# A change to a kernel

A Trainium2 kernel in raw Bass. Each change is traced through the code before it is run; then its result is given, and at the end why.

## The inputs

From the reference program:

~~~python
D_MODEL = 2048
BATCH = 1
SEQ = 256
DEPTH = 2
Q_BLOCK = 128
ROPE_THETA = 500000.0
ROPE_FRACTION_DENOM = 4
NORM_EPS = 1e-6
A_HEADS = 4
A_QK_DIM = 64
A_V_DIM = 128
B_HEADS = 4
B_HEAD_DIM = 128
IDX_HEADS = 8
IDX_DIM = 64
IDX_TOPK_MAX = 256
C_HEADS = 8
C_NOPE_DIM = 128
C_ROPE_DIM = 64
C_QK_DIM = C_NOPE_DIM + C_ROPE_DIM
C_V_DIM = 128
C_KV_RANK = 512
N_BRANCHES = 3
A_OUT = A_HEADS * A_V_DIM
B_OUT = B_HEADS * B_HEAD_DIM
C_OUT = C_HEADS * C_V_DIM
MIX_WIDTH = A_OUT + B_OUT + C_OUT
IN_WIDTHS = (
    A_HEADS * 2 * A_QK_DIM,
    A_HEADS * 2 * A_QK_DIM,
    A_OUT,
    B_HEADS * B_HEAD_DIM,
    B_HEAD_DIM,
    B_HEAD_DIM,
    IDX_HEADS * IDX_DIM,
    IDX_DIM,
    IDX_HEADS,
    C_HEADS * C_QK_DIM,
    C_KV_RANK,
    C_ROPE_DIM,
    N_BRANCHES * D_MODEL,
)
IN_WIDTH = sum(IN_WIDTHS)
D_FF = ((8 * D_MODEL + 3 * 256 - 1) // (3 * 256)) * 256
kernel_name = 'hybrid_gated_diff_dsa_mla_block'
_drawn_inputs = setup_inputs
def setup_inputs(seed: int = 0) -> dict:
    key = jax.random.key(seed)
    ks = jax.random.split(key, 20)
    def nrm(k, shape, scale):
        return jax.random.normal(k, shape, jnp.float32) * scale
    def gain(k, n):
        return 1.0 + 0.02 * jax.random.normal(k, (DEPTH, n), jnp.float32)
    return {
        'x': nrm(ks[0], (BATCH, SEQ, D_MODEL), 1.0),
        'attn_norm': gain(ks[1], D_MODEL),
        'w_in': nrm(ks[2], (DEPTH, D_MODEL, IN_WIDTH), D_MODEL ** -0.5),
        'a_q_norm': gain(ks[3], A_QK_DIM),
        'a_k_norm': gain(ks[4], A_QK_DIM),
        'a_lambda': nrm(ks[5], (DEPTH, 4, A_QK_DIM), 0.1),
        'a_sub_norm': gain(ks[6], A_V_DIM),
        'b_q_norm': gain(ks[7], B_HEAD_DIM),
        'b_k_norm': gain(ks[8], B_HEAD_DIM),
        'idx_k_norm': gain(ks[9], IDX_DIM),
        'c_q_norm': gain(ks[10], C_QK_DIM),
        'c_kv_norm': gain(ks[11], C_KV_RANK),
        'w_kv_b': nrm(ks[12], (DEPTH, C_KV_RANK, C_HEADS * (C_NOPE_DIM + C_V_DIM)), C_KV_RANK ** -0.5),
        'c_k_norm': gain(ks[13], C_QK_DIM),
        'w_branch': nrm(ks[14], (DEPTH, MIX_WIDTH, D_MODEL), MIX_WIDTH ** -0.5),
        'w_out': nrm(ks[15], (DEPTH, D_MODEL, D_MODEL), D_MODEL ** -0.5),
        'ffn_norm': gain(ks[16], D_MODEL),
        'w_gate_up': nrm(ks[17], (DEPTH, D_MODEL, 2 * D_FF), D_MODEL ** -0.5),
        'w_down': nrm(ks[18], (DEPTH, D_FF, D_MODEL), D_FF ** -0.5),
    }
def setup_inputs(seed=0):
    import zlib
    import numpy as np
    out = dict(_drawn_inputs(seed))
    spreads = {}
    factors = {'attn_norm': 3.419,
     'a_q_norm': 8.0,
     'a_k_norm': 8.0,
     'a_sub_norm': 7.711,
     'b_q_norm': 8.0,
     'b_k_norm': 8.0,
     'idx_k_norm': 6.831,
     'c_q_norm': 8.0,
     'c_kv_norm': 8.0,
     'c_k_norm': 8.0,
     'ffn_norm': 2.701}
    for name, (base, spread) in spreads.items():
        noise = np.random.default_rng([zlib.crc32(name.encode()), seed]).standard_normal(out[name].shape)
        drawn = base * np.exp(spread * noise) if base else spread * noise
        out[name] = __import__('jax').numpy.asarray(drawn.astype(out[name].dtype))
    for name, factor in factors.items():
        out[name] = (out[name] * factor).astype(out[name].dtype)
    return out
~~~

## The kernel

This version passes the check below. Parts that the changes do not touch are left out, as marked.

~~~python
import math
from contextlib import ExitStack, contextmanager
import numpy as np
import concourse.bass as bass
from concourse import mybir
from concourse.alu_op_type import AluOpType as ALU
F32 = mybir.dt.float32
F32R = mybir.dt.float32r
ACT = mybir.ActivationFunctionType
AX = mybir.AxisListType.X
ds = bass.ds
P = 128
SEQ, D, DEPTH = 256, 2048, 2
NT = SEQ // P
KT = D // P
A_HEADS, A_QK, A_V = 4, 64, 128
B_HEADS, B_DIM = 4, 128
I_HEADS, I_DIM = 8, 64
C_HEADS, C_NOPE, C_ROPE, C_V, C_RANK = 8, 128, 64, 128, 512
# ... lines 20 to 23 left out
D_FF = ((8 * D + 3 * 256 - 1) // (3 * 256)) * 256
W_COLS = [2 * A_HEADS * A_QK, 2 * A_HEADS * A_QK, A_HEADS * A_V, B_HEADS * B_DIM, B_DIM, B_DIM,
          I_HEADS * I_DIM, I_DIM, I_HEADS, C_HEADS * C_QK, C_RANK, C_ROPE]
AQ, AK, AV, BQ, BK, BV, IQ, IK, IW, CQ, CKV, CKR, GATES = [sum(W_COLS[:n]) for n in range(len(W_COLS) + 1)]
N = 512
KU = 2
RING = 4
UB = 8
PC = GATES // 10
PROJ1, PROJ2 = 6, 4
NG = 3 * D // N
NC = D // N
NF = D_FF // N
B_A = PROJ1 + PROJ2
B_KV = B_A + A_HEADS
B_C = B_KV + 1
B_BR = B_C + C_HEADS
B_OUT = B_BR + NC
B_FF = B_OUT + NC
B_DN = B_FF + 2 * NF
BLOCKS = B_DN + NF
assert PC * 10 == GATES and PC <= N and C_HEADS + A_HEADS == NG and NF % 2 == 1
G_A, G_KV, G_C, ACT_GROUPS = B_A, B_A + A_HEADS, B_A + A_HEADS + NC, B_A + NG + NC
# ... lines 47 to 52 stand in the diff
TAKEN = float(np.float32(-3.4e38))
ROT = {"a": A_QK // 4, "b": B_DIM // 4, "c": C_ROPE}
ROPE_AT = {"a": 0, "b": 2 * ROT["a"], "c": 2 * (ROT["a"] + ROT["b"])}
ROPE_W = 2 * sum(ROT.values())
GAINS = [("a_q_norm", A_QK), ("a_q_norm", A_QK), ("a_k_norm", A_QK), ("a_k_norm", A_QK), ("a_sub_norm", A_V),
         ("b_q_norm", B_DIM), ("b_k_norm", B_DIM), ("idx_k_norm", I_DIM), ("c_q_norm", C_QK), ("c_k_norm", C_QK)]
GA, _, _, _, GSUB, GBQ, GBK, GIK, GCQ, GCK, G_W = [sum(w for _, w in GAINS[:n]) for n in range(len(GAINS) + 1)]
# ... lines 60 to 68 left out
class Steps:
    def __init__(self, eng, sem, mark):
        self.eng, self.sem, self.mark, self.base, self.n = eng, sem, mark, 0, 0
    def hold(self):
        self.eng.sem_inc(self.mark, 1)
    def __call__(self, ins, wait=True):
# ... lines 75 to 79 left out
    def turn(self, i, count, stride):
        base, n = self.base, self.n
        self.base, self.n = base + n + i * stride, 0
        yield
        assert 0 < self.n < stride, (self.n, stride)
        self.eng.sem_inc(self.sem, stride - self.n)
        self.base, self.n = base, n + count * stride
def hybrid_trunk(nc, x, attn_norm, w_in, a_q_norm, a_k_norm, a_lambda, a_sub_norm, b_q_norm, b_k_norm,
                 idx_k_norm, c_q_norm, c_kv_norm, w_kv_b, c_k_norm, w_branch, w_out, ffn_norm,
                 w_gate_up, w_down, rope_tab, out):
    gain_of = dict(a_q_norm=a_q_norm, a_k_norm=a_k_norm, a_sub_norm=a_sub_norm, b_q_norm=b_q_norm,
                   b_k_norm=b_k_norm, idx_k_norm=idx_k_norm, c_q_norm=c_q_norm, c_k_norm=c_k_norm)
    gate_store = nc.dram_tensor("gate_store", (DEPTH * NG, P, NT * N), F32, kind="Internal").ap()
    with ExitStack() as ctx:
# ... lines 94 to 97 left out
        acc = ctx.enter_context(nc.psum_tensor("acc", [P, 8, 512], F32))
        xs = sb("xs", [P, NT, D])
        opa = [sb("opa_hi", [P, KT, SEQ], F32R), sb("opa_lo", [P, KT, SEQ], F32R)]
        opb = [sb("opb_hi", [P, KT, SEQ], F32R), sb("opb_lo", [P, KT, SEQ], F32R)]
        raw = sb("w_raw", [P, RING, KU, N])
        w_hi = sb("w_hi", [P, RING, KU, N], F32R)
        w_lo = sb("w_lo", [P, RING, KU, N], F32R)
# ... lines 105 to 110 left out
        gains = sb("gains", [P, G_W])
# ... lines 112 to 115 left out
        stats = sb("stats", [P, 48])
# ... lines 117 to 119 left out
        root_sb = sb("root_sb", [P, 48])
# ... lines 121 to 129 left out
        proj = arena[:, 0:NT * GATES].rearrange("p (t n) -> p t n", t=NT)
# ... lines 131 to 135 left out
        hid_t = arena[:, 0:4 * NF * SEQ].rearrange("p (k s) -> p k s", k=4 * NF)
        lamb = small[:, 3840:4096].rearrange("p (f d) -> p f d", f=4)
# ... lines 138 to 155 left out
        raw_landed = [sem(f"raw_landed{s}") for s in range(RING)]
        hi_ready, unit_done = sem("hi_ready"), sem("unit_done")
        lo_ready = sem("lo_ready")
        act_emptied, dve_emptied = sem("act_emptied"), sem("dve_emptied")
        const_landed, gains_landed = sem("const_landed"), sem("gains_landed")
        stored = [sem(f"stored{j}") for j in range(NC)]
        x_ready = [sem(f"x_ready{j}") for j in range(NC)]
        rope_landed = sem("rope_landed")
        pool_const, gcol_t, gains_free = sem("pool_const"), sem("gcol_t"), sem("gains_free")
# ... lines 165 to 167 left out
        gnow_ready = sem("gnow_ready")
        x_t, x_hi, x_lo = sem("x_t"), sem("x_hi"), sem("x_lo")
# ... lines 170 to 175 left out
        head = {h: {n: sem(f"{h}_{n}") for n in ("staged", "qk_t", "qk_sb", "scored", "maxed", "exped", "p_ready",
# ... lines 177 to 180 left out
        sig_ready, h_t, h_sb, jit_hi, jit_lo = (sem("sig_ready"), sem("h_t"), sem("h_sb"), sem("jit_hi"), sem("jit_lo"))
        block = ctx.enter_context(nc.Block())
        def units(l, blk):
            return l * (BLOCKS * UB) + blk * UB
        def lo_count(n, m):
            return n + (m + 1 + RING)
        def bank(pair, t=None, n=N):
            return acc[:, 2 * pair:2 * pair + 2, 0:n] if t is None else acc[:, 2 * pair + t, 0:n]
        @block.sync
        def _(sp):
            def weights(w, k_units):
                return w.rearrange("l (u k p) n -> p (l u) k n", k=KU, p=P), k_units
            win, wkv, wbr, wout, wgu, wdn = (weights(w_in, UB), weights(w_kv_b, 2), weights(w_branch, UB),
                                             weights(w_out, UB), weights(w_gate_up, UB), weights(w_down, 2 * NF))
            def unit(n, m, w, l, u, col, width=N):
                slot = m % RING
# ... lines 197 to 236 stand in the diff
            for j in range(NC):
                sp.wait_ge(x_ready[j], 16 * (DEPTH + 1))
                sp.dma_start(out_rows[:, :, j * N:(j + 1) * N], xs[:, :, j * N:(j + 1) * N]).then_inc(stored[j], 16)
            for j in range(NC):
                sp.wait_ge(stored[j], 16)
        @block.gpsimd
        def _(pool):
            pool.memset(ident[:, :], 0.0).then_inc(pool_const, 1)
            pool.memset(causal[:, :], 0.0).then_inc(pool_const, 1)
            pool.memset(raw[:, :, :, PC:N], 0.0).then_inc(pool_const, 1)
            pool.sem_inc(lo_ready, RING)
            pool.wait_ge(pool_const, 3)
            pool.affine_select(out=ident[:, :], in_=ident[:, :], compare_op=ALU.not_equal, fill=1.0, base=0,
                               pattern=[[-1, P]], channel_multiplier=1).then_inc(pool_const, 1)
            for b in (0, 2):
                d = causal[:, b * P:(b + 1) * P]
                pool.affine_select(out=d, in_=d, compare_op=ALU.is_ge, fill=NEG, base=0,
                                   pattern=[[-1, P]], channel_multiplier=1).then_inc(pool_const, 1)
        @block.tensor
# ... lines 256 to 268 stand in the diff
                    if need:
                        need(m)
                    unit(n, m0 + m, op, KU * m, pair, m == 0, m == UB - 1, width)
                    if m in after:
                        after[m]()
            def rows_to_cols(b0, rows, tiles=4):
                for k in range(tiles):
                    for t in range(NT):
                        at = k * SEQ + t * P
                        mm = pe.transpose(acc[:, b0 + at // 512, at % 512:at % 512 + P],
                                          rows[:, t, k * P:(k + 1) * P], ident[:, :])
                return mm
            def scores(out, q, k, done):
                for j in range(len(q)):
                    pe.matmul(out[:, 0:P], q[j][:, 0:P], k[j][:, 0:P], start=(j == 0), stop=(j == len(q) - 1))
                for j in range(len(q)):
                    mm = pe.matmul(out[:, P:KEYS], q[j][:, P:SEQ], k[j], start=(j == 0), stop=(j == len(q) - 1))
                if done is not None:
                    mm.then_inc(done, 1)
            def probs_t(b, e, done):
                for j in range(3):
                    mm = pe.transpose(acc[:, b, j * P:(j + 1) * P], e[:, j * P:(j + 1) * P], ident[:, :])
                mm.then_inc(done, 1)
            def out_t(b, v, pt, done):
                pe.matmul(acc[:, b, 0:SEQ], v[:, 0], pt[:, 0:SEQ], start=True, stop=False)
                pe.matmul(acc[:, b, P:SEQ], v[:, 1], pt[:, SEQ:KEYS], start=False, stop=True).then_inc(done, 1)
            pe.wait_ge(pool_const, 6)
# ... lines 296 to 316 stand in the diff
                    h = l * PROJ2 + i * 2
                    for e in range(2):
                        pe.wait_ge(act_emptied, g + (e + 1))
                        last = i * 2 + e == PROJ2 - 1
                        def ckv_cols():
                            pe.wait_ge(act_emptied, l * ACT_GROUPS + (2 + PROJ1 + 2))
                            pe.wait_ge(i_sb, h + e)
                            rows_to_cols(4, proj[:, :, CKV:CKV + C_RANK]).then_inc(ckv_t, 1)
                        def pair_t():
# ... lines 326 to 328 left out
                            for t in range(NT):
                                pe.transpose(acc[:, 4, t * P:(t + 1) * P], bq_rows[:, t], ident[:, :])
                                pe.transpose(acc[:, 4, SEQ + t * P:SEQ + (t + 1) * P], ik_rows[:, t], ident[:, :])
                                mm = pe.transpose(acc[:, 5, t * P:(t + 1) * P], proj[:, t, BK:BK + P], ident[:, :])
                            mm.then_inc(i_t, 1)
# ... lines 334 to 341 left out
                with pe.Fori(0, A_HEADS // 2) as i:
# ... lines 343 to 345 left out
                    for e in range(2):
                        pe.wait_ge(act_emptied, g + (e + 1))
                        def a_t():
                            pe.wait_ge(A["staged"], h + (e + 1))
                            for m in range(2):
                                for t in range(NT):
                                    mm = pe.transpose(acc[:, 4, m * SEQ + t * P:m * SEQ + (t + 1) * P],
                                                      qk_rows[:, m, t], ident[:, :])
                            mm.then_inc(A["qk_t"], 1)
# ... lines 355 to 373 left out
                for j in range(NC):
                    pe.wait_ge(act_emptied, l * ACT_GROUPS + (G_KV + j + 1))
                    if j == NC - 1:
                        pe.wait_ge(A["o_out"], (l + 1) * A_HEADS + 1)
# ... lines 378 to 380 left out
                with pe.Fori(0, C_HEADS // 2) as i:
# ... lines 382 to 385 left out
                    for e in range(2):
                        pe.wait_ge(act_emptied, g + (e + 1))
                        def c_t():
# ... lines 389 to 392 left out
                            for b, rows in ((4, q_rows), (5, k_rows)):
                                for j in range(2):
                                    for t in range(NT):
                                        mm = pe.transpose(acc[0:half, b, j * SEQ + t * P:j * SEQ + (t + 1) * P],
# ... lines 397 to 410 left out
                        def b_t():
                            pe.wait_ge(B["staged"], hb + 1)
                            for t in range(NT):
                                mm = pe.transpose(acc[:, 5, t * P:(t + 1) * P], bq_rows[:, t], ident[:, :])
# ... lines 415 to 428 left out
                def branches(n, j, after):
                    for r, (pair, k0, us) in enumerate(((0, 4, (0, 1)), (3, 8, (2, 3, 4, 5)), (1, 0, (6, 7)))):
                        pe.wait_ge(dve_emptied, l * DVE_GROUPS + j * 3 + (r + 1))
                        if after is first_chunk:
                            if r == 0:
                                pe.wait_ge(act_emptied, l * ACT_GROUPS + (ACT_GROUPS - 1 + 2))
                                pe.wait_ge(B["o_out"], (l + 1) * B_HEADS + 1)
                            if r == 2:
                                pe.wait_ge(act_emptied, (l + 1) * ACT_GROUPS + 2)
                                pe.wait_ge(ao_lo, l + 1)
                            if r == 1:
                                pe.wait_ge(C["o_out"], (l + 1) * C_HEADS + 1)
# ... lines 441 to 444 left out
                def ao_cols():
                    pe.wait_ge(ao_rows, l + 1)
                    rows_to_cols(4, proj[:, :, 0:A_HEADS * A_V]).then_inc(ao_t, 1)
                first_chunk = {2: ao_cols}
                branches(units(l, B_BR), 0, first_chunk)
                with pe.Fori(1, NC) as j:
                    n = pe.snap(units(l, B_BR) + j * UB)
                    def merged_rolled():
                        pe.wait_ge(m_rows, l * NC + j)
                        pe.wait_ge(m_lo, l * NC + j)
                        rows_to_cols(4, nat).then_inc(m_t, 1)
                    branches(n, j, {1: merged_rolled})
                def x_cols(j):
                    pe.wait_ge(dve_emptied, l * DVE_GROUPS + (CREDIT + V_OUT + j + 1))
                    pe.wait_ge(x_lo, l * (2 * NC) + (NC + j))
                    rows_to_cols(4, xs[:, :, j * N:(j + 1) * N]).then_inc(x_t, 1)
                for j in range(NC):
                    pe.wait_ge(dve_emptied, l * DVE_GROUPS + (CREDIT + (V_OUT - 3 + j if j < 2 else V_OUT + j - 2) + 1))
                    def last_merged():
                        pe.wait_ge(m_rows, l * NC + NC)
                        pe.wait_ge(m_lo, l * NC + NC)
                        rows_to_cols(4, nat).then_inc(m_t, 1)
# ... lines 467 to 471 left out
                    def next_x():
# ... lines 473 to 476 left out
                def hidden_t(j):
                    pe.wait_ge(dve_emptied, l * DVE_GROUPS + (j * 2 + (CREDIT + V_FF + 2)))
                    pe.wait_ge(h_sb, l * NF + j + 1)
                    rows_to_cols(4, nat).then_inc(h_t, 1)
# ... lines 481 to 485 left out
                for e in range(2):
                    pe.wait_ge(dve_emptied, l * DVE_GROUPS + (CREDIT + V_FF + e - 1))
                    whole(units(l, B_FF), e * UB, opb, e, {1: lambda: x_cols(NC - 1)} if e == 0 else {}, N,
                          need_ff if e == 0 else None)
                with pe.Fori(1, NF) as j:
                    n = pe.snap(units(l, B_FF) + j * (2 * UB))
                    for e in range(2):
                        pe.wait_ge(dve_emptied, l * DVE_GROUPS + j * 2 + (CREDIT + V_FF + e - 1))
                        if e == 0:
                            whole(n, 0, opb, 0, {1: lambda: hidden_t(j - 1)})
                        else:
                            whole(n, UB, opb, 1, {})
                def down(n, m0, kk, value, first, last, after={}):
                    pe.wait_ge(jit_lo, value)
                    for c in range(NC):
                        if first and c < 2:
                            pe.wait_ge(dve_emptied, l * DVE_GROUPS + (CREDIT + V_DN + c - 1))
# ... lines 503 to 509 stand in the diff
                with pe.Fori(0, (NF - 3) // 2) as i:
# ... lines 511 to 518 stand in the diff
                return act.activation(out, in_, ACT.Copy, scale=scale)
            def hi(n, nq, m):
                s = m % RING
                act.wait_ge(raw_landed[s], nq + 16 * (m // RING + 1))
                act.wait_ge(unit_done, n + (m + 1))
                copy(w_hi[:, s], raw[:, s]).then_inc(hi_ready, 1)
            def through(n, nq, m0, after, units_=UB):
                for m in range(UB):
                    if m < units_:
                        hi(n, nq, m0 + m + RING)
                    if m in after:
                        after[m](n)
# ... lines 531 to 535 left out
            def done(n, m):
                act.wait_ge(unit_done, n + (RING + m + 1))
            def root(value, v, r):
                act.wait_ge(var_ready, value)
                act.activation(r, v, ACT.Sqrt).then_inc(root_ready, 1)
            def split_hi(value, t_sem, dst, b0, gain, h_sem):
                act.wait_ge(t_sem, value)
                src = acc[:, b0:b0 + 2, :].rearrange("p b (k s) -> p (b k) s", s=SEQ)
                if gain is None:
                    copy(dst, src).then_inc(h_sem, 1)
                    return
# ... lines 547 to 592 stand in the diff
                        through(n, nq, e * UB, {7: lambda n: leave_proj(n, e * UB + 7, e, i * (2 * PC) + e * PC)})
                root(l * ROOTS + 2, stats[:, 0:44], root_sb[:, 0:44])
                for i in range(PROJ2 // 2):
                    n, nq = bases(l, PROJ1 + i * 2)
                    h = l * PROJ2 + i * 2
                    for e in range(2):
                        def pair_sb(n):
                            act.wait_ge(i_t, h + (e + 1))
                            copy(q_t, acc[:, 4, :])
                            copy(bk_t[:, :], acc[:, 5, 0:SEQ]).then_inc(i_sb, 1)
# ... lines 603 to 614 left out
                def save_gate(n, m, e, value, chunk, saved):
# ... lines 616 to 619 left out
                    ins.then_inc(act_emptied, 1)
                    act.wait_ge(act_emptied, value)
# ... lines 622 to 631 left out
                with act.Fori(0, A_HEADS // 2) as i:
                    n, nq = bases(l, B_A, i, 2)
                    h = act.snap(l * A_HEADS + i * 2)
                    for e in range(2):
                        def a_qk_sb(n):
                            act.wait_ge(A["qk_t"], h + (e + 1))
                            copy(q_t, acc[:, 4, :]).then_inc(A["qk_sb"], 1)
                        def a_p_sb(n):
                            act.wait_ge(A["p_t"], h + (e + 1))
                            copy(p_t[:, 0], acc[:, 4, 0:KEYS]).then_inc(A["p_sb"], 1)
# ... lines 642 to 654 left out
                def leave_kv(m):
                    j = m // 2
                    done(n, m)
                    copy(kv_rows[:, :, j * N:(j + 1) * N], bank(j % 2)).then_inc(act_emptied, 1)
# ... lines 659 to 728 left out
                def load_c(n):
                    act.wait_ge(C["o_out"], (l + 1) * C_HEADS + 1)
# ... lines 731 to 765 left out
                def sigmoids(n, m, value):
                    done(n, m)
                    act.wait_ge(dve_emptied, value)
# ... lines 769 to 778 left out
                def first_sig(n):
                    act.wait_ge(rx_ready, l * 2 + 2)
                    sigmoids(n, UB - 1, l * DVE_GROUPS + (CREDIT + V_FF))
                through(n, nq, 0, {1: lambda n: x_hi_of(NC - 1), 4: first_ffn, 7: first_sig})
                through(n, nq, UB, {})
                with act.Fori(1, NF - 1) as j:
                    n, nq = bases(l, B_FF, j, 2)
                    through(n, nq, 0, {1: lambda n: hidden_sb(l * NF + j, j - 1),
                                       7: lambda n: sigmoids(n, UB - 1, l * DVE_GROUPS + j * 2 + (CREDIT + V_FF))})
# ... lines 788 to 794 stand in the diff
                n, nq = bases(l, B_DN - 1)
                through(n, nq, 0, {4: lambda n: jit(l * NF + 3, 1, 1)})
                n, nq = bases(l, B_DN)
                through(n, nq, 0, {1: lambda n: hidden_sb(l * NF + NF, NF - 1)})
                with act.Fori(0, (NF - 3) // 2) as i:
                    n, nq = bases(l, B_DN + 1, i, 2)
                    for e in range(2):
                        through(n, nq, e * UB, {1: lambda n: jit(l * NF + i * 2 + (e + 4), i * 2 + (e + 2), e)})
# ... lines 803 to 807 left out
        def _(dve):
            step = Steps(dve, dve_step, dve_mark)
            def wait(s, v):
                dve.wait_ge(s, v)
            def tt(out, a, b, op):
                return dve.tensor_tensor(out, a, b, op)
# ... lines 814 to 837 left out
            def reciprocal_roots(value, a, b, out, ready):
# ... lines 839 to 844 left out
                tt(out, y, z, ALU.mult).then_inc(ready, 1)
            def chunk_squares(j):
                v = tmp[:, 0:NT * N].rearrange("p (t n) -> p t n", t=NT)
                c = xs[:, :, j * N:(j + 1) * N]
                step(tt(v, c, c, ALU.mult))
                step(dve.tensor_reduce(xsq[:, :, j], v, AX, ALU.add))
            def row_factors(l, which, value):
                step(dve.tensor_reduce(stats[:, 0:NT], xsq[:, :, :], AX, ALU.add))
                mean(0, NT, D).then_inc(var_ready, 1)
                wait(var_ready, value)
                reciprocal_roots(value, 0, NT, rx[:, 2 * which:2 * which + 2], rx_ready)
                wait(rx_ready, l * 2 + which + 1)
            def split_lo(value, h_sem, hi_, lo_, b0, gain_, l_sem):
                wait(h_sem, value)
                src = acc[:, b0:b0 + 2, :].rearrange("p b (k s) -> p (b k) s", s=SEQ)
                if gain_ is None:
                    tt(lo_, src, hi_.bitcast(F32), ALU.subtract).then_inc(l_sem, 1)
# ... lines 862 to 866 left out
            def softmax_in(S, value, b0, maps, scale, mask):
                m0, m1 = maps[0], maps[-1] + 1
# ... lines 869 to 885 left out
            def lo(n, m):
                s = m % RING
                wait(hi_ready, n + (m + 1))
                tt(w_lo[:, s], raw[:, s], w_hi[:, s].bitcast(F32), ALU.subtract).then_inc(lo_ready, 1)
            def through(n, m0, after, units_=UB, before={}):
                for m in range(UB):
                    for f in before.get(m, ()):
                        f()
                    if m < units_:
                        lo(n, m0 + m + RING)
                    for f in after.get(m, ()):
                        f()
# ... lines 898 to 901 left out
            dve.sem_inc(dve_emptied, CREDIT)
            dve.sem_inc(gains_free, 1)
            dve.sem_inc(i_summed, 1)
            dve.sem_inc(head["a"]["o_out"], 1)
            dve.sem_inc(head["b"]["o_out"], 1)
            dve.sem_inc(head["c"]["o_out"], 1)
            dve.sem_inc(gate_saved, 16)
            wait(gcol_t, 1)
# ... lines 910 to 925 stand in the diff
                    dots = tmp[:, 0:2 * A_QK].rearrange("p (f d) -> p f d", f=2)
                    step(tt(dots, lamb[:, 0::2], lamb[:, 1::2], ALU.mult))
                    dve.tensor_reduce(lam[:, 0:2], dots, AX, ALU.add).then_inc(lam_dots, 1)
                    step(dve.tensor_scalar(gains[:, GSUB:GSUB + A_V], gains[:, GSUB:GSUB + A_V],
                                           laminit[:, ds(l, 1), 1:2].rearrange("p a b -> p (a b)"), None, ALU.mult))
                def projected(block):
                    wait(act_emptied, l * ACT_GROUPS + (2 + block + 1))
                s_a = stats[:, 0:32].rearrange("p (t h) -> p t h", t=NT)
# ... lines 934 to 943 stand in the diff
                    1: [lambda: projected_squares(BK, proj[:, :, BQ:BK], 4, stats[:, 34:42].rearrange("p (t h) -> p t h", t=NT)),
                        lambda: projected_squares(BV, proj[:, :, BK:BV], 1, stats[:, 42:44].rearrange("p (t h) -> p t h", t=NT))]})
                projected(PROJ1 - 1)
                squares(heads(proj[:, :, IK:IW], 1), stats[:, 32:34].rearrange("p (t h) -> p t h", t=NT))
                step(mean(0, 34, A_QK))
                mean(34, 44, B_DIM).then_inc(var_ready, 1)
                wait(var_ready, l * ROOTS + 2)
# ... lines 951 to 981 left out
                for i in range(PROJ2):
                    n = units(l, PROJ1 + i)
                    def stage_pair():
                        dve.tensor_copy(bq_rows, proj[:, :, ds(IQ + i * P, P)]).then_inc(i_staged, 1)
# ... lines 986 to 992 left out
                    def pair_sums():
                        wait(i_relu, l * PROJ2 + i + 1)
# ... lines 995 to 1002 left out
                        wait(i_summed, l * PROJ2 + i + 2)
# ... lines 1004 to 1081 left out
                with dve.Fori(0, C_HEADS // 2) as i, step.turn(i, C_HEADS // 2, 64):
# ... lines 1083 to 1097 left out
                    def out_lo(S, value, b, kt):
                        wait(S["o_hi"], value)
                        at = ds(kt, 1)
# ... lines 1101 to 1124 left out
                wait(var_ready, l * ROOTS + 4)
# ... lines 1126 to 1130 left out
                dve.sem_inc(gains_free, 1)
                dve.sem_inc(ao_rows, 1)
                m_ = nat[:, :, :]
                def merge_part(j, n, e0, r, piece):
                    pair, last = ((0, 1), (3, 5), (1, 7))[r]
                    wait(unit_done, n + (RING + last + 1))
                    wait(gate_open, l * (NC * 3) + j * 3 + (r + 1))
                    gate = gates[:, ds(piece, 1)].rearrange("p k (t n) -> p (k t) n", t=NT)
                    tt(t_row if r else m_, bank(pair), gate, ALU.mult).then_inc(dve_emptied, 1)
                    wait(dve_emptied, e0 + (CREDIT + r + 1))
                    if r == 1:
                        step(tt(m_, m_, t_row, ALU.add))
                    if r == 2:
                        tt(m_, m_, t_row, ALU.add).then_inc(m_rows, 1)
# ... lines 1145 to 1157 left out
                def x_chunk(j):
                    wait(unit_done, units(l, B_OUT + j) + (RING + UB))
                    c = slice(j * N, (j + 1) * N)
                    tt(xs[:, :, c], xs[:, :, c], bank(j % 2), ALU.add).then_inc(dve_emptied, 1)
                    wait(dve_emptied, l * DVE_GROUPS + (CREDIT + V_OUT + j + 1))
# ... lines 1163 to 1170 left out
                def gate_part(j):
                    wait(sig_ready, l * NF + j + 1)
# ... lines 1173 to 1177 left out
                    ins.then_inc(dve_emptied, 1)
                    wait(dve_emptied, l * DVE_GROUPS + j * 2 + (CREDIT + V_FF + 1))
                def up_part(j, n):
                    wait(unit_done, n + (RING + 2 * UB))
                    wait(h_sb, l * NF + j + 1)
                    for t in range(NT):
                        ins = dve.scalar_tensor_tensor(nat[:, t], bank(1, t), rx[:, 2 + t:3 + t], gg[:, t],
                                                       ALU.mult, ALU.mult)
                        if t == 0:
                            step(ins, False)
# ... lines 1188 to 1194 stand in the diff
                               4: [lambda: row_factors(l, 1, l * ROOTS + 5)]})
                through(n, UB, {1: [lambda: gate_part(0)], 7: [lambda: up_part(0, n)]})
                with dve.Fori(1, NF - 1) as j, step.turn(j - 1, NF - 2, 16):
                    n = dve.snap(units(l, B_FF) + j * (2 * UB))
                    through(n, 0, {})
                    through(n, UB, {1: [lambda: gate_part(j)], 7: [lambda: up_part(j, n)]})
                n = units(l, B_FF + 2 * (NF - 1))
                through(n, 0, {5: [lambda: jit(l * NF + 1, 0, 0)]})
                through(n, UB, {1: [lambda: gate_part(NF - 1)], 5: [lambda: jit(l * NF + 2, 1, 1)],
                                7: [lambda: up_part(NF - 1, n)]})
                through(units(l, B_DN), 0, {
                    3: [lambda: dve.tensor_copy(gnow[:, 0:KT], gcol[:, ds(l * KT + KT, KT)]).then_inc(gnow_ready, 1)]})
                with dve.Fori(0, (NF - 3) // 2) as i:
                    n = dve.snap(units(l, B_DN + 1) + i * (2 * UB))
# ... lines 1209 to 1221 stand in the diff
def kernel(**inputs):
    import numpy as _np
    import concourse.bacc as _bacc
    from concourse import mybir as _mybir
    from concourse.bass_utils import run_bass_kernel_spmd as _run
# ... lines 1227 to 1238 left out
~~~

## The check

Each version is built for the chip and then run in the instruction-level simulator with its race detector on. The run must end, and the outputs must be finite and agree with the reference within bounds. A version can fail by a data race, a semaphore race, a deadlock, NaN or inf, wrong values, a read of memory that it has not written, or a refusal by the build. The simulator fills memory that was never written with NaN and refuses most reads of bytes that still belong to an earlier tile. The race detector takes semaphore waits and drains, with what follows from them, as order. Queue order serves between TensorE's matmuls and transposes, except in the row-tile case below; on another engine it does not order a compute instruction's write after an earlier compute instruction's read, whatever the distance. It also counts as data races, when nothing orders them, two engines on one PSUM bank and 32-partition quadrant, reads included; two matmuls from different row tiles of one tiling mode into one bank and quadrant; and two Pool instructions in which different Q7 cores both read or both write the same 16 partitions, the cores being counted from each operand's start partition. A wait on an engine's compute instruction covers its earlier compute instructions. Most reads of SBUF or PSUM bytes last written under another tensor's name are refused, padding included.

## Change 1, to the kernel above

~~~diff
--- before.py
+++ after.py
@@ -47,6 +47,7 @@
 V_OUT, V_FF, V_DN, DVE_GROUPS = 3 * NC, 4 * NC, 4 * NC + 2 * NF, 5 * NC + 2 * NF
 CREDIT = 3
 ROOTS = 5
+JIT = KT // 2
 KEYS = 3 * P
 SEG = [(0, P), (P, 3 * P)]
 NEG = -3e38
@@ -197,40 +198,61 @@
                 sp.wait_ge(lo_ready, lo_count(n, m - RING))
                 view, per = w
                 sp.dma_start(raw[:, slot:slot + 1, :, 0:width],
-                             view[:, ds(l * per + u, 1), :, ds(col, width)]).then_inc(raw_landed[slot], 16)
-            with sp.Fori(0, DEPTH) as l:
-                with sp.Fori(0, PROJ1) as c:
-                    n = sp.snap(units(l, 0) + c * UB)
+                             view[:, l * per + u:l * per + u + 1, :, col:col + width]).then_inc(raw_landed[slot], 16)
+            def load_x(j):
+                sp.dma_start(xs[:, :, j * N:(j + 1) * N], x_rows[:, :, j * N:(j + 1) * N]).then_inc(x_ready[j], 16)
+            def load_gain(l, i):
+                at, (name, width) = sum(w for _, w in GAINS[:i]), GAINS[i]
+                sp.dma_start(gains[:, at:at + width],
+                             gain_of[name][l:l + 1, :].to_broadcast([P, width])).then_inc(gains_landed, 16)
+            def load_lambda(l):
+                sp.dma_start(lamb, a_lambda.rearrange("l f d -> l (f d)")[l:l + 1, :].to_broadcast([P, 4 * A_QK])
+                             .rearrange("p (f d) -> p f d", f=4)).then_inc(gains_landed, 16)
+            x_rows = x.rearrange("a (t p) n -> p (a t) n", p=P)
+            for l in range(DEPTH):
+                for m in range(UB):
+                    if l == 0 and m < NC:
+                        load_x(m)
+                    unit(units(l, 0), m, win, l, m, 0, PC)
+                sp.wait_ge(gains_free, l + 1)
+                for m in range(UB):
+                    unit(units(l, 1), m, win, l, m, PC, PC)
+                    for i in range(2 * m, min(2 * m + 2, len(GAINS))):
+                        load_gain(l, i)
+                    if m == UB - 1:
+                        load_lambda(l)
+                for c in range(2, PROJ1):
+                    n = units(l, 0) + c * UB
                     for m in range(UB):
                         unit(n, m, win, l, m, c * PC, PC)
-                with sp.Fori(0, PROJ2) as c:
-                    n = sp.snap(units(l, PROJ1) + c * UB)
+                for c in range(0, PROJ2):
+                    n = units(l, PROJ1) + c * UB
                     for m in range(UB):
                         unit(n, m, win, l, m, (PROJ1 + PROJ2 - 1) * PC - c * PC, PC)
-                with sp.Fori(0, A_HEADS) as c:
-                    n = sp.snap(units(l, B_A) + c * UB)
+                for c in range(0, A_HEADS):
+                    n = units(l, B_A) + c * UB
                     for m in range(UB):
                         unit(n, m, win, l, m, GATES + c * N)
                 for m in range(UB):
                     unit(units(l, B_KV), m, wkv, l, m % 2, (m // 2) * N)
-                with sp.Fori(0, C_HEADS) as c:
-                    n = sp.snap(units(l, B_C) + c * UB)
+                for c in range(0, C_HEADS):
+                    n = units(l, B_C) + c * UB
                     for m in range(UB):
                         unit(n, m, win, l, m, GATES + A_HEADS * N + c * N)
-                with sp.Fori(0, NC) as c:
-                    n = sp.snap(units(l, B_BR) + c * UB)
+                for c in range(0, NC):
+                    n = units(l, B_BR) + c * UB
                     for m, u in enumerate((2, 3, 4, 5, 6, 7, 0, 1)):
                         unit(n, m, wbr, l, u, c * N)
-                with sp.Fori(0, NC) as c:
-                    n = sp.snap(units(l, B_OUT) + c * UB)
+                for c in range(0, NC):
+                    n = units(l, B_OUT) + c * UB
                     for m in range(UB):
                         unit(n, m, wout, l, m, c * N)
-                with sp.Fori(0, NF) as c:
-                    n = sp.snap(units(l, B_FF) + c * (2 * UB))
+                for c in range(0, NF):
+                    n = units(l, B_FF) + c * (2 * UB)
                     for m in range(2 * UB):
                         unit(n, m, wgu, l, m % UB, c * N + (m // UB) * D_FF)
-                with sp.Fori(0, NF) as c:
-                    n = sp.snap(units(l, B_DN) + c * UB)
+                for c in range(0, NF):
+                    n = units(l, B_DN) + c * UB
                     for m in range(UB):
                         unit(n, m, wdn, l, c * 2 + m % 2, (m // 2) * N)
             out_rows = out.rearrange("a (t p) n -> p (a t) n", p=P)
@@ -256,13 +278,17 @@
         def _(pe):
             def unit(n, m, op, kt, pair, first, last, width=N):
                 s = m % RING
-                pe.wait_ge(lo_ready, lo_count(n, m))
-                passes = [(op[0], w_hi), (op[0], w_lo), (op[1], w_hi)]
+                pe.wait_ge(hi_ready, n + (m + 1))
                 for k in range(KU):
                     for t in range(NT):
-                        for j, (a, w) in enumerate(passes):
-                            mm = pe.matmul(bank(pair, t, width), a[:, kt + k, t * P:(t + 1) * P], w[:, s, k, 0:width],
-                                           start=(first and k == 0 and j == 0), stop=(last and k == KU - 1 and j == 2))
+                        for j in range(2):
+                            pe.matmul(bank(pair, t, width), op[j][:, kt + k, t * P:(t + 1) * P], w_hi[:, s, k, 0:width],
+                                      start=(first and k == 0 and j == 0), stop=False)
+                pe.wait_ge(lo_ready, lo_count(n, m))
+                for k in range(KU):
+                    for t in range(NT):
+                        mm = pe.matmul(bank(pair, t, width), op[0][:, kt + k, t * P:(t + 1) * P], w_lo[:, s, k, 0:width],
+                                       start=False, stop=(last and k == KU - 1))
                 mm.then_inc(unit_done, 1)
             def whole(n, m0, op, pair, after, width=N, need=None):
                 for m in range(UB):
@@ -296,21 +322,28 @@
             pe.wait_ge(const_landed, 16 * 3)
             pe.transpose(acc[:, 7, 0:72], small[0:72, 0:P], ident[0:72, 0:72]).then_inc(gcol_t, 1)
             pe.sem_inc(unit_done, RING)
-            with pe.Fori(0, DEPTH) as l:
-                for j in range(NC):
-                    pe.wait_ge(x_ready[j], l * 16 + 16)
-                    if j == NC - 1:
-                        pe.wait_ge(gnow_ready, 1)
-                    rows_to_cols(2 * j, xs[:, :, j * N:(j + 1) * N]).then_inc(x_t, 1)
+            def first_x_cols(l, j):
+                pe.wait_ge(x_ready[j], l * 16 + 16)
+                rows_to_cols(2 * j, xs[:, :, j * N:(j + 1) * N]).then_inc(x_t, 1)
+            for l in range(DEPTH):
                 def need_x(m):
                     if m % 2 == 0:
                         pe.wait_ge(x_lo, l * (2 * NC) + (m // 2 + 1))
-                with pe.Fori(0, PROJ1 // 2) as i:
+                if l == 0:
+                    first_x_cols(0, 0)
+                    first_x_cols(0, 1)
+                    pe.wait_ge(gnow_ready, 1)
+                rest = {0: lambda: first_x_cols(0, 2), 2: lambda: first_x_cols(0, 3)} if l == 0 else \
+                    {1: lambda: first_x_cols(l, 3)}
+                for e in range(2):
+                    pe.wait_ge(act_emptied, l * ACT_GROUPS + (e + 1))
+                    whole(units(l, 0), e * UB, opa, e, rest if e == 0 else {}, PC, need_x if e == 0 else None)
+                with pe.Fori(1, PROJ1 // 2) as i:
                     n = pe.snap(units(l, 0) + i * (2 * UB))
                     g = pe.snap(l * ACT_GROUPS + i * 2)
                     for e in range(2):
                         pe.wait_ge(act_emptied, g + (e + 1))
-                        whole(n, e * UB, opa, e, {}, PC, need_x)
+                        whole(n, e * UB, opa, e, {}, PC)
                 for i in range(PROJ2 // 2):
                     n = units(l, PROJ1 + i * 2)
                     g = l * ACT_GROUPS + PROJ1 + i * 2
@@ -503,7 +536,7 @@
                         if first and c == 2:
                             pe.wait_ge(h_sb, l * NF + (NF + 1))
                         for u in range(2):
-                            unit(n, m0 + 2 * c + u, opa, 4 * (kk % 2) + KU * u, c, first and u == 0, last and u == 1)
+                            unit(n, m0 + 2 * c + u, opa, JIT + 4 * (kk % 2) + KU * u, c, first and u == 0, last and u == 1)
                             if 2 * c + u in after:
                                 after[2 * c + u]()
                 down(units(l, B_DN), 0, 0, l * NF + 1, True, False, {1: lambda: hidden_t(NF - 1)})
@@ -511,8 +544,11 @@
                     n = pe.snap(units(l, B_DN + 1) + i * (2 * UB))
                     for e in range(2):
                         down(n, e * UB, 1 + e, l * NF + i * 2 + (e + 2), False, False)
+                next_x = {4: lambda: first_x_cols(l + 1, 0), 5: lambda: first_x_cols(l + 1, 1),
+                          7: lambda: first_x_cols(l + 1, 2)}
                 for e in range(2):
-                    down(units(l, BLOCKS - 2 + e), 0, 1 + e, l * NF + (NF - 1 + e), False, e == 1)
+                    down(units(l, BLOCKS - 2 + e), 0, 1 + e, l * NF + (NF - 1 + e), False, e == 1,
+                         next_x if e == 1 and l + 1 < DEPTH else {})
         @block.scalar
         def _(act):
             def copy(out, in_, scale=1.0):
@@ -547,46 +583,44 @@
                 for k in range(4):
                     ins = copy(dst[:, k], src[:, k], gain[:, k:k + 1])
                 ins.then_inc(h_sem, 1)
-            def load_gains(l):
-                at = 0
-                for name, width in GAINS:
-                    act.dma_start(gains[:, at:at + width],
-                                  gain_of[name][ds(l, 1), :].to_broadcast([P, width])).then_inc(gains_landed, 16)
-                    at += width
-                act.dma_start(lamb, a_lambda.rearrange("l f d -> l (f d)")[ds(l, 1), :].to_broadcast([P, 4 * A_QK])
-                              .rearrange("p (f d) -> p f d", f=4)).then_inc(gains_landed, 16)
             row = 0
             for g in (attn_norm, ffn_norm, c_kv_norm):
                 rows = g.rearrange("l (k p) -> (l k) p", p=P)
                 act.dma_start(small[row:row + rows.shape[0], 0:P], rows).then_inc(const_landed, 16)
                 row += rows.shape[0]
-            x_rows = x.rearrange("a (t p) n -> p (a t) n", p=P)
-            for j in range(NC):
-                act.dma_start(xs[:, :, j * N:(j + 1) * N], x_rows[:, :, j * N:(j + 1) * N]).then_inc(x_ready[j], 16)
             act.dma_start(rope_sb[:, :, :], rope_tab.rearrange("(t p) n -> p t n", p=P)).then_inc(rope_landed, 16)
             act.sem_inc(act_emptied, 2)
             act.wait_ge(pool_const, 6)
             act.sem_inc(m_lo, 1)
             act.sem_inc(h_sb, 1)
-            with act.Fori(0, DEPTH) as l:
+            for l in range(DEPTH):
                 n, nq = bases(l, 0)
-                for j in range(NC):
-                    hi(n, nq, j)
-                    if j == 0:
-                        act.wait_ge(gnow_ready, l + 1)
+                def first_x_hi(j):
                     split_hi(l * (2 * NC) + (j + 1), x_t, opa[0][:, 4 * j:4 * j + 4], 2 * j,
                              gnow[:, 4 * j:4 * j + 4], x_hi)
-                act.wait_ge(gains_free, l + 1)
-                load_gains(l)
+                hi(n, nq, 0)
+                act.wait_ge(gnow_ready, l + 1)
+                first_x_hi(0)
+                hi(n, nq, 1)
+                first_x_hi(1)
+                hi(n, nq, 2)
+                if l == 0:
+                    first_x_hi(2)
+                    hi(n, nq, 3)
+                    first_x_hi(3)
+                else:
+                    hi(n, nq, 3)
+                    first_x_hi(2)
                 def leave_proj(n, m, pair, col):
                     done(n, m)
                     act.wait_ge(rx_ready, l * 2 + 1)
                     for t in range(NT):
                         ins = copy(proj[:, t, ds(col, PC)], bank(pair, t, PC), rx[:, t:t + 1])
                     ins.then_inc(act_emptied, 1)
-                through(n, nq, 0, {5: lambda n: root(l * ROOTS + 1, stats[:, 0:2], root_sb[:, 0:2]),
-                                   7: lambda n: leave_proj(n, 7, 0, 0)})
-                through(n, nq, UB, {7: lambda n: leave_proj(n, UB + 7, 1, PC)})
+                through(n, nq, 0, {1: lambda n: first_x_hi(3)} if l else {})
+                through(n, nq, UB, {0: lambda n: root(l * ROOTS + 1, stats[:, 0:2], root_sb[:, 0:2]),
+                                    2: lambda n: leave_proj(n, 7, 0, 0),
+                                    7: lambda n: leave_proj(n, UB + 7, 1, PC)})
                 with act.Fori(1, PROJ1 // 2) as i:
                     n, nq = bases(l, 0, i, 2)
                     for e in range(2):
@@ -788,7 +822,7 @@
                     through(n, nq, UB, {})
                 def jit(value, kk, slot):
                     act.wait_ge(h_sb, value)
-                    copy(opa[0][:, 4 * slot:4 * slot + 4], hid_t[:, ds(kk * 4, 4)]).then_inc(jit_hi, 1)
+                    copy(opa[0][:, JIT + 4 * slot:JIT + 4 * slot + 4], hid_t[:, ds(kk * 4, 4)]).then_inc(jit_hi, 1)
                 n, nq = bases(l, B_FF + 2 * (NF - 1))
                 through(n, nq, 0, {1: lambda n: hidden_sb(l * NF + NF - 1, NF - 2), 4: lambda n: jit(l * NF + 2, 0, 0),
                                    7: lambda n: sigmoids(n, UB - 1, l * DVE_GROUPS + (2 * (NF - 1) + CREDIT + V_FF))})
@@ -910,16 +944,34 @@
             step(dve.tensor_copy(gcol[:, :], acc[:, 7, 0:72]))
             dve.tensor_copy(gnow[:, 0:KT], gcol[:, 0:KT]).then_inc(gnow_ready, 1)
             wait(pool_const, 6)
-            LAYER = 1500
-            step.hold()
-            with dve.Fori(0, DEPTH) as l, step.turn(l, DEPTH, LAYER):
+            def x_done(l, j):
+                wait(unit_done, units(l, BLOCKS - 1) + (RING + 2 * j + 2))
+                c = slice(j * N, (j + 1) * N)
+                tt(xs[:, :, c], xs[:, :, c], bank(j), ALU.add).then_inc(dve_emptied, 1)
+                wait(dve_emptied, l * DVE_GROUPS + (CREDIT + V_DN + j + 1))
+                dve.sem_inc(x_ready[j], 16)
+            for l in range(DEPTH):
                 A, B, C = head["a"], head["b"], head["c"]
                 step(dve.tensor_copy(gnow[:, KT:2 * KT], gcol[:, ds(l * KT + DEPTH * KT, KT)]), False)
                 step(dve.tensor_copy(gnow[:, 2 * KT:], gcol[:, ds(l * 4 + 2 * DEPTH * KT, 4)]))
-                for j in range(NC):
-                    lo(units(l, 0), j)
+                def first_x_lo(j):
                     split_lo(l * (2 * NC) + (j + 1), x_hi, opa[0][:, 4 * j:4 * j + 4], opa[1][:, 4 * j:4 * j + 4],
                              2 * j, gnow[:, 4 * j:4 * j + 4], x_lo)
+                lo(units(l, 0), 0)
+                first_x_lo(0)
+                if l:
+                    x_done(l - 1, 2)
+                lo(units(l, 0), 1)
+                first_x_lo(1)
+                lo(units(l, 0), 2)
+                if l:
+                    x_done(l - 1, 3)
+                    lo(units(l, 0), 3)
+                    first_x_lo(2)
+                else:
+                    first_x_lo(2)
+                    lo(units(l, 0), 3)
+                    first_x_lo(3)
                 def lambdas():
                     wait(gains_landed, (l + 1) * (16 * (len(GAINS) + 1)))
                     wait(rope_landed, 16)
@@ -934,10 +986,11 @@
                 def projected_squares(col, src, h, dst):
                     projected(col // PC)
                     squares(heads(src, h), dst)
-                through(units(l, 0), 0, {j: [lambda j=j: chunk_squares(j)] for j in range(NC)} |
-                        {5: [lambda: row_factors(l, 0, l * ROOTS + 1)]})
-                through(units(l, 1), 0, {0: [lambdas]})
-                through(units(l, 2), 0, {1: [lambda: projected_squares(AK, proj[:, :, AQ:AK], 8, s_a[:, :, 0:8])]})
+                through(units(l, 0), 0, {2 * j + 1: [lambda j=j: chunk_squares(j)] for j in range(NC)}, UB,
+                        {2: [lambda: first_x_lo(3)]} if l else {})
+                through(units(l, 1), 0, {0: [lambda: row_factors(l, 0, l * ROOTS + 1)]})
+                through(units(l, 2), 0, {0: [lambdas],
+                                         1: [lambda: projected_squares(AK, proj[:, :, AQ:AK], 8, s_a[:, :, 0:8])]})
                 through(units(l, 3), 0, {1: [lambda: projected_squares(AV, proj[:, :, AK:AV], 8, s_a[:, :, 8:16])]})
                 through(units(l, 4), 0, {})
                 through(units(l, 5), 0, {
@@ -1188,7 +1241,7 @@
                     ins.then_inc(dve_emptied, 1)
                 def jit(value, kk, slot):
                     wait(jit_hi, value)
-                    s = slice(4 * slot, 4 * slot + 4)
+                    s = slice(JIT + 4 * slot, JIT + 4 * slot + 4)
                     tt(opa[1][:, s], hid_t[:, ds(kk * 4, 4)], opa[0][:, s].bitcast(F32), ALU.subtract).then_inc(jit_lo, 1)
                 n = units(l, B_FF)
                 through(n, 0, {2: [lambda: x_chunk_lo(NC - 1)], 3: [lambda: chunk_squares(NC - 1)],
@@ -1209,13 +1262,10 @@
                     for e in range(2):
                         through(n, e * UB, {2: [lambda: jit(l * NF + i * 2 + (e + 3), i * 2 + (e + 2), e)]})
                 through(units(l, BLOCKS - 2), 0, {2: [lambda: jit(l * NF + NF, NF - 1, 0)]})
-                def x_done(j):
-                    wait(unit_done, units(l, BLOCKS - 1) + (RING + 2 * j + 2))
-                    c = slice(j * N, (j + 1) * N)
-                    tt(xs[:, :, c], xs[:, :, c], bank(j), ALU.add).then_inc(dve_emptied, 1)
-                    wait(dve_emptied, l * DVE_GROUPS + (CREDIT + V_DN + j + 1))
-                    dve.sem_inc(x_ready[j], 16)
-                through(units(l, BLOCKS - 1), 0, {2 * j + 1: [lambda j=j: x_done(j)] for j in range(NC)}, UB - RING)
+                tail = {1: [lambda: x_done(l, 0)], 3: [lambda: x_done(l, 1)]}
+                if l == DEPTH - 1:
+                    tail |= {5: [lambda: x_done(l, 2)], 7: [lambda: x_done(l, 3)]}
+                through(units(l, BLOCKS - 1), 0, tail, UB - RING)
 _INS = ['x', 'attn_norm', 'w_in', 'a_q_norm', 'a_k_norm', 'a_lambda', 'a_sub_norm', 'b_q_norm', 'b_k_norm',
         'idx_k_norm', 'c_q_norm', 'c_kv_norm', 'w_kv_b', 'c_k_norm', 'w_branch', 'w_out', 'ffn_norm',
         'w_gate_up', 'w_down']
~~~

### Trace

1. Hunks in order.
- Constants: `JIT = KT // 2` = 8.
- SP: layers and blocks unrolled; loads of `xs`, `gains` and `lamb` move from the ACT queue to SP.
- PE `unit`: `w_hi` passes run after `hi_ready`, `w_lo` passes after `lo_ready`.
- PE layer start: `first_x_cols` is interleaved with block 0; `need_x` is kept for e=0 only.
- PE `down`: operand slots are offset by `JIT`; the last block of layer 0 gets transposes of the next x.
- ACT: layer loop unrolled, DMAs dropped, `first_x_hi` interleaved, `root`/`leave_proj` moved into block 1; jit slots offset.
- DVE: layer loop and its `step.turn` removed, `x_done` 2 and 3 carried into the next layer, squares, row factors and lambdas later; jit slots offset.

2. Numbers: KT=16, NC=4, UB=8, RING=4, GATES=5000, PC=500, D_FF=5632, NF=11. `unit_done` starts at 4, `lo_ready` at 4 (Pool), `act_emptied` at 2, `dve_emptied` at 3.

3. SP indices. `view[:, l * per + u:l * per + u + 1, :, col:col + width]` gives the same rows as `ds`. For wdn, per=22 and u runs to 10*2+1=21. The slot guard `lo_ready >= lo_count(n, m - RING)` is unchanged. Gains: m=0..4 load pairs 0..9, m=5..7 have empty ranges, and m=7 adds lambda; 11 loads give 176, equal to `(l + 1) * (16 * (len(GAINS) + 1))`.

4. Can SP overwrite layer 0's gains or lamb while another engine still uses them, now that ACT does not issue the load? The first gain load of layer 1 follows `unit(units(1,1), 0)`, which waited for lo of block 0 unit 4. That lo follows its `hi_ready`, whose hi waited for unit 0 of layer 1. So ACT, DVE and PE have all left layer 0. The constants in `small` use columns 0:128; lamb is 3840:4096. Closed.

5. Does the split `unit` spoil accumulation? For each t the bank differs (`2 * pair + t`). `start` is true only at k=0, j=0, once per bank; every later matmul has `start=False`. The Trainium skill says such a flag clears bits over the bank and quadrants written, and that later unflagged matmuls add where bits are set. No other group opens in the same bank between. `w_hi` is awaited by `hi_ready >= n + (m + 1)`, the same count as DVE's own wait, and `w_lo` by the old wait. Overwriting `w_hi[s]` waits for `unit_done >= n+m+1`, i.e. unit m-4 complete, and `unit_done` sits on the last, lo, matmul. Writing `w_lo[s]` follows `hi_ready`, hence the same. Closed.

6. Layer 0 start. PE transposes chunks 0 and 1 to banks 0..3, then waits `gnow_ready`, so bank 7 (gcol) has been read before chunk 3 is written to banks 6,7. ACT: hi 0, x_hi 0, hi 1, x_hi 1, hi 2, then x_hi 2 needing chunk 2 from PE after unit 0. Unit 0 needs x_lo 1, hi 0, lo 0; all are earlier in ACT and DVE. Unit 2 needs x_lo 2, hi 2, lo 2, all before the chunk 2 split. After unit 2, chunk 3 comes; unit 3 needs lo 3, which DVE does after x_lo 2. Units 4 and 6 need x_lo 3 and 4. No cycle. Block 0 writes banks 0,1 only after x_lo 1; block 1 writes banks 2,3 after x_lo 2 was seen at m=2.

7. Layer boundary, last block of layer 0 (units 0..7). DVE in `through(..., UB - RING)`: lo 4, lo 5, x_done 0 (needs units 0,1), lo 6, lo 7, x_done 1 (needs units 2,3). All lo's of this block are then done, so PE is not starved by the deferred x_done 2 and 3. After unit 4, PE waits `x_ready[0] >= 32`: 16 from the load and 16 from x_done, met. It writes banks 0,1, which x_done 0 has read. After unit 5, chunk 1 goes to banks 2,3, likewise.
DVE then does lo(0) of layer 1: ACT hi 0 waits `n + 1`, i.e. unit 4 done. x_hi 0 waits x_t 9 (4+4 per layer, plus 1), x_lo 0 follows, then x_done 2 (units up to 5). PE passes unit 5 on `x_ready[1]` alone. hi 1 needs unit 5, hi 2 needs unit 6. After unit 7 PE waits `x_ready[2]`, given by x_done 2, which needs only x_lo 0. x_done 3 follows lo 2 and needs unit 7. Then ACT hi 3 (unit 7), x_hi 2 and DVE lo 3, x_lo 2. No cycle.

8. First block of layer 1. Units 0,1 need x_lo 9. After unit 1 PE waits `x_ready[3]` and writes banks 6,7, read before by x_done 3. ACT: hi 4 (unit 0), hi 5 (unit 1), then x_hi 3. DVE: lo 4, lo 5, chunk_squares 0, then `before` at m=2: x_lo 3. Unit 6 needs x_lo 12. Both sides have the same order, and nothing PE needs up to unit 5 comes after x_lo 3. Closed.

9. Are opa bytes overwritten under the running down block? NF-1=10 gives slot 0, so units 0..7 read opa 8..11. x_hi 0 and 1 write 0..3 and 4..7, whose last readers are earlier blocks. x_hi 2 writes 8..11 only after x_t from the transpose issued behind unit 7; the Trainium skill says matmuls complete in program order. x_hi 3 writes 12..15, last read by kk=9. jit writes, `down` and the DVE lo slices all use the `JIT` offset, top index 16 = KT. The first jit, at the last FF block, follows the hi waits that finish B_OUT. This also closes.

10. PSUM sharing during the overlap: x_done 2 reads banks 4,5 while PE runs units 6,7 on 6,7; ACT reads 2,3. DVE's split_lo waits for x_hi on the same bank. x_done 3 reads 6,7 after unit 7, while PE may be in banks 4,5 or 0,1. No bank has two engines.

11. Row factors. chunk_squares run at m=1,3,5,7 of block 0; each xs chunk was ordered by x_lo or by x_done's own wait on `dve_emptied`. `row_factors` runs at block 1 m=0 after lo 12; ACT's root runs after hi 12 (unit 8). rx_ready then frees `leave_proj(n, 7, 0, 0)` at m=2, whose hi 14 needs unit 10, with lo 10 already done. PE block 2 needs that first evacuation, `g + 1` = 3. No cycle. Stats 0:2 are read by root before DVE gets root_ready, so later stats writes are safe.

12. Lambdas at block 2 m=0: gains are loaded by SP during block 1, needing `gains_free` and lo's up to block 1 m=3. ACT reaches `root(l * ROOTS + 2)` with no lam_dots wait in the printed lines before it. `tmp` reuse is separated by the later `step` wait.

13. `dve_emptied` counts: x_done keeps the order 0..3 with nothing between; waits are `CREDIT + V_DN + j + 1`. x_ready ends at 48, the final SP wait. `gnow[:, KT:]` of layer 1 is written after x_done 1; its layer 0 readers precede the hi's already awaited.

14. Step counts: with an integer base, inner `turn` yields base + n + i*stride and restores base, n + count*stride. `__call__` and `bases` are left out; whether they or `snap` mind an integer layer cannot be read. Closures over l run at once; `next_x` is rebound only after its earlier use.

15. Weighing: no fault followed from the printed lines. The riskiest access is the transpose of the next x into banks 0..5 and the opa writes during the last down block. It is closed by `pe.wait_ge(x_ready[j], l * 16 + 16)` together with the `JIT` offset. The remaining doubt lies in hidden helpers with integer layers. The forecast is a pass.

Verdict before the run: it passes the check (chance of passing: 83 in 100).

### Result

The version passed the check. It also gave the right result on a Trainium2 chip.

## Why change 1 passed

A near version failed with a data race:

~~~text
RaceCondition: Single-core race (core 0)
WRITE(opa_hi) without proper synchronization with prior op READ(opa_hi) which is PE instruction #6594, but this WRITE is only synchronized with PE instructions through #6585.
Prior Instruction I-5941 :  PE Matmult wait:S[lo_ready]>=514 out=[dt.float32@acc_set+2048:[[4096, 128], [1, 512]]] in=[dt.float32r@w_lo_set+1024:[[4096, 128], [1, 512]], dt.float32r@opa_hi_set+512:[[4096, 128], [1, 128]]] start_tensor_calc=False stop_tensor_calc=False tile_size=(128, 128) tile_position=(0, 0) 
[cut]
~~~

From that version to this one:

~~~diff
--- before.py
+++ after.py
@@ -48,4 +48,5 @@
 CREDIT = 3
 ROOTS = 5
+JIT = KT // 2
 KEYS = 3 * P
 SEG = [(0, P), (P, 3 * P)]
@@ -536,5 +537,5 @@
                             pe.wait_ge(h_sb, l * NF + (NF + 1))
                         for u in range(2):
-                            unit(n, m0 + 2 * c + u, opa, 4 * (kk % 2) + KU * u, c, first and u == 0, last and u == 1)
+                            unit(n, m0 + 2 * c + u, opa, JIT + 4 * (kk % 2) + KU * u, c, first and u == 0, last and u == 1)
                             if 2 * c + u in after:
                                 after[2 * c + u]()
@@ -822,5 +823,5 @@
                 def jit(value, kk, slot):
                     act.wait_ge(h_sb, value)
-                    copy(opa[0][:, 4 * slot:4 * slot + 4], hid_t[:, ds(kk * 4, 4)]).then_inc(jit_hi, 1)
+                    copy(opa[0][:, JIT + 4 * slot:JIT + 4 * slot + 4], hid_t[:, ds(kk * 4, 4)]).then_inc(jit_hi, 1)
                 n, nq = bases(l, B_FF + 2 * (NF - 1))
                 through(n, nq, 0, {1: lambda n: hidden_sb(l * NF + NF - 1, NF - 2), 4: lambda n: jit(l * NF + 2, 0, 0),
@@ -1241,5 +1242,5 @@
                 def jit(value, kk, slot):
                     wait(jit_hi, value)
-                    s = slice(4 * slot, 4 * slot + 4)
+                    s = slice(JIT + 4 * slot, JIT + 4 * slot + 4)
                     tt(opa[1][:, s], hid_t[:, ds(kk * 4, 4)], opa[0][:, s].bitcast(F32), ALU.subtract).then_inc(jit_lo, 1)
                 n = units(l, B_FF)
~~~

The riskiest place is the end of layer 0. The last `down` block takes hidden chunk 10 and is called with kk = 2, so `JIT + 4 * (kk % 2) + KU * u` reads `opa` tiles 8 to 11. Meanwhile `first_x_hi(0)` and `first_x_hi(1)` write tiles 0 to 3 and 4 to 7 of the next layer's operand. Their only order after PE is the transposes that `next_x` issues behind units 4 and 5, and the `hi` waits on units 4 and 5, so units 5 to 7 may still be reading under `first_x_hi(0)`, and units 6 and 7 under `first_x_hi(1)`. The offset `JIT` keeps the bytes apart. `first_x_hi(2)` does write 8 to 11, but only after the transpose issued behind unit 7, whose `x_t` covers the earlier PE reads.

The near version lacks the offset in the three places that use it: that block then reads tiles 0 to 3, the bytes `first_x_hi(0)` writes. Its message fits: a WRITE of `opa_hi` with a prior PE READ at `opa_hi_set+512`, the `w_lo` matmul into `acc_set+2048`, synchronized only through an earlier PE instruction (#6585, against #6594). The message does not name the writer, but `lo_ready` 514 is `lo_count(504, 5)`: unit 5 of the last block of layer 0, reading tile 2 into bank 4. The next write of that tile in the code is in `first_x_hi(0)`, which waits only for unit 4 and the transposes behind it.

The deciding rule comes from the message: a write must be ordered after the earlier read of the same bytes.

The trace in hindsight. Step 9 decided it: tiles 8 to 11 read, 0 to 7 written early, and 8 to 11 rewritten only behind unit 7.

Step 4 holds even with the deferred `x_done(l - 1, 2)` and `x_done(l - 1, 3)`: DVE runs both before the `lo` of block 0 unit 4 that SP waits for.

Step 14 rested on left-out lines (`__call__`, `bases`) and step 12 partly on them; the pass settles for the simulator and the one chip run that integer layers build and run.

To carry over. When the next phase's operand writes are pulled forward under a running matmul block, list which tiles that block still reads after the last awaited unit, and check that the early writes miss them or wait for a later PE instruction.
